# A change to a kernel

A Trainium2 kernel in Tile for eight cores. Each change is traced through the code before it is run; then its result is given, and at the end why.

## The inputs

From the reference program:

~~~python
D_MODEL = 1024
BATCH = 1
SEQ = 128
DEPTH = 1
DEC_BATCH = 1
DEC_SEQ = 1024
PAST_LEN = 128
GRID_W = 64
D_MIX = D_MODEL
WA = D_MIX // 2
HEAD_A = 64
HA = WA // HEAD_A
WB = D_MIX - WA
HB = 8
BW = WB // HB
R_W = 64
R_A = 64
R_G = 128
D_FF = 2816
CONV_B = 4
CONV_B_LEFT = 2
CONV_F = 3
CONV_F_LEFT = 1
LRU_C = 8.0
N_DIR = 2
EPS = 1e-6
LNX_EPS = 64e-5
KK_EPS = 1e-12
DECAY_SCALE = 0.6065306597126334
P_IN = 3 * WA + R_W + R_A + R_G + 2 * WB
SPLITS = (WA, 2 * WA, 3 * WA, 3 * WA + R_W, 3 * WA + R_W + R_A, 3 * WA + R_W + R_A + R_G,
          3 * WA + R_W + R_A + R_G + WB)
kernel_name = 'hybrid_rwkv7_rglru_prefix_diffusion_step'
~~~

## The kernel

This version passes the check below. Parts that the changes do not touch are left out, as marked.

~~~python
import numpy as np
import ml_dtypes
import concourse.bass as bass
import concourse.tile as tile
from concourse import mybir
from concourse.libnrt import PhysicalAddress, get_dma_mask_from_physical, logical_to_physical_core_id
F32 = mybir.dt.float32
BF16 = mybir.dt.bfloat16
AF = mybir.ActivationFunctionType
OP = mybir.AluOpType
C8 = ("core_a", "core_b", "hbm")
GROUPS = [list(range(8))]
D = 1024
NT = 9
T = 1152
NCH = 18
NCOL = 150
DFF = 2816
NF = 22
DECAY = 0.6065306597126334
RANGES = [(0, 512), (512, 512), (1024, 128)]
# ... lines 22 to 49 left out
        same = (s // (2 * m)) == (t // (2 * m))
# ... lines 51 to 57 left out
    same = (p // 64) == (q // 64)
# ... lines 59 to 63 left out
def _halo():
    col = np.ones((8, NCOL))
# ... lines 66 to 69 left out
def kernel(tc, ins, outs, dbg=None):
    nc = tc.nc
    pid = nc.partition_id()
    V, S, G, PE = nc.vector, nc.scalar, nc.gpsimd, nc.tensor
    def mm(out, lhsT, rhs, start=True, stop=True, **k):
        return PE.matmul(out, lhsT=lhsT, rhs=rhs, start=start, stop=stop, **k)
    cst_np = _constants()
    cst_d = nc.inline_tensor(cst_np, name="cst_tab")
    halo_d = nc.inline_tensor(_halo(), name="halo_tab")
    import contextlib
# ... lines 80 to 88 stand in the diff
        cst = per.tile([128, cst_np.shape[1]], BF16, name="cst")
        o = 0
        def take(n):
            nonlocal o
# ... lines 93 to 95 left out
        ident = take(128)
# ... lines 97 to 100 left out
        dup = take(128)
        cen = take(64)
# ... lines 103 to 105 left out
        halo = per.tile([128, NCOL], BF16, name="halo")
        ar = stack.enter_context(tc.sbuf_pool(name="ar", bufs=1))
        def at(kb, shape, dt, name):
            return ar.tile(shape, dt, name=name, offset=int(kb * 1024))
# ... lines 110 to 117 left out
        modT = per.tile([128, 48, 2], F32, name="modT")
# ... lines 119 to 122 left out
        fst = per.tile([128, 66], BF16, name="fst")
# ... lines 124 to 146 left out
        hdup = lambda r0, ap: G.dma_start(out=vc[r0:r0 + 8, :].rearrange("h (d c) -> h d c", d=2),
                                          in_=ap.unsqueeze(1).to_broadcast([8, 2, 64]))
        S.dma_start(out=vq[0:8, :], in_=rows(ins["c"][0, :]))
        S.dma_start(out=vq[8:16, :], in_=rows(ins["c_ctx"][:]))
# ... lines 151 to 153 left out
        nc.sync.dma_start(out=xo[:], in_=ins["x_sample"][0])
        load_win(nc.sync, 1536, 1792)
        G.dma_start(out=xp[:], in_=ins["x_prompt"][0, bass.ds(pid * 16, 16), :])
# ... lines 157 to 162 stand in the diff
        nc.sync.dma_start(out=wupf[0:64], in_=ins["rw_w_up"][0].rearrange("d r c -> r d c"))
        nc.sync.dma_start(out=wupf[64:65].rearrange("p d c -> p (d c)"), in_=ins["rw_w0"][0].flatten().unsqueeze(0))
        nc.sync.dma_start(out=aupf[64:128], in_=ins["rw_a_up"][0].rearrange("d r c -> r d c"))
        wz = per.tile([128, 512], BF16, name="wz")
        V.memset(wz[:], 0.0)
        def warm(n, w=512):
            q = pt([128, 512])
            for _ in range(n):
# ... lines 171 to 179 stand in the diff
        XW = at(153, [65, 144], BF16, "XW")
        V.memset(XW[64:65, :], 1.0)
        V.memset(vd[:], 0.0)
# ... lines 183 to 186 left out
        PE.transpose(q[:], vq[:], ident[0:16, 0:16])
        warm(6)
        S.activation(sgc[:], q[:], AF.Sigmoid)
# ... lines 190 to 194 left out
        with tc.issue_after(i_sc.ins):
            S.activation(junk[:], xo[:], AF.Square, accum_out=ssum[:, 0:1])
# ... lines 197 to 200 left out
            for h in range(2):
                mm(qm[h][0:2, 0:384], scT[:, :, k], wm[:, k, h * 384:(h + 1) * 384], start=(k == 0), stop=(k == 7))
        i_mr0 = V.tensor_copy(mrow[:, 0:384], qm[0][0:2, 0:384])
# ... lines 204 to 211 stand in the diff
                gate(win[0:1, 0, c0:c0 + 1], mrow[0:1, 383:384])
                gate(win[0:1, 0, c0:c0 + 1], mrow[0:1, 767:768])
                load_win(nc.sync, c0, c0 + 512)
# ... lines 215 to 219 left out
            for c_ in (0, 1):
                G.tensor_scalar(rstd[:, c_:c_ + 1], ssum[:, c_:c_ + 1], 1.0 / D, 1e-6, OP.mult, OP.add)
                G.tensor_tensor(rstd[:, c_:c_ + 1], rstd[:, c_:c_ + 1], cpow[:, 0:1], OP.pow)
# ... lines 223 to 225 left out
            for k in range(8):
                PE.transpose(q[:, k, :], xn[:, k * 128:(k + 1) * 128], ident)
# ... lines 228 to 242 left out
            cc.wait_inc(cc.sems[0], inc, acquire=[mall[:]])
# ... lines 244 to 256 left out
        gaw = per.tile([64, 2, 128], BF16, name="gaw")
# ... lines 258 to 262 left out
        s0 = per.tile([128, 64], BF16, name="s0")
# ... lines 264 to 285 left out
        a2 = per.tile([128, 8, 2], F32, name="a2")
# ... lines 287 to 297 left out
        oV, oP, oG, oE, oKt, oKh, oR, oK, oB, oBh, oXB, NS = 0, 144, 192, 258, 260, 388, 516, 644, 772, 900, 1028, 1172
        src = at(163.5, [128, 8, NS], BF16, "src")
        ad = at(82, [128, 8, NS], BF16, "ad")
        asp = at(154, [16, 8, 194], BF16, "asp")
        adp = per.tile([128, 194], BF16, name="adp")
# ... lines 303 to 348 left out
        for h0, n in ((0, 3), (3, 3), (6, 2)):
# ... lines 350 to 359 left out
        with tc.issue_after(i_sig.ins):
            i_set = S.preload_act_table_set("natural_log_exp_and_others")
# ... lines 362 to 365 left out
        def cums(h):
            with tc.issue_after(i_set.ins):
# ... lines 368 to 371 left out
                S.activation(E[:, h, 0:3, :], q[:], AF.Exp, scale=-DECAY)
                S.activation(E[:, h, 3, :], q[:, 0, :], AF.Exp, scale=DECAY)
        def norm(i):
            with tc.issue_after(i_set.ins):
                sl = slice(i * 384, (i + 1) * 384)
                q = pt([128, 384])
                mm(q[:], bones, flat(SQ)[:, sl])
                S.activation(flat(NRM)[:, sl], q[:], AF.Ln, bias=ekk[:, 0:1])
                S.activation(flat(NRM)[:, sl], flat(NRM)[:, sl], AF.Exp, scale=-0.5)
        V.tensor_tensor(KD[:], Kc[:], KA[:], OP.mult)
        V.tensor_scalar(nA[:], As[:], -1.0, None, OP.mult)
        for h in range(0, 8, 2):
            cums(h)
            cums(h + 1)
# ... lines 386 to 391 stand in the diff
        sm = lambda t_: t_[:, :, 0:128]
        G.tensor_tensor(src[:, :, oKh:oKh + 128], sm(KD), E[:, :, 2, :], OP.mult)
        V.tensor_tensor(src[:, :, oK:oK + 128], sm(KK), E[:, :, 1, :], OP.mult)
        V.tensor_tensor(src[:, :, oB:oB + 128], sm(AKK), E[:, :, 3, :], OP.mult)
        V.tensor_tensor(src[:, :, oKt:oKt + 128], sm(KD), E[:, :, 3, :], OP.mult)
        V.tensor_tensor(src[:, :, oBh:oBh + 128], sm(AKK), E[:, :, 2, :], OP.mult)
        for i, t_ in enumerate((KK, KD, AKK)):
            G.tensor_copy(src[:, :, oP + 16 * i:oP + 16 * i + 16], t_[:, :, 128:144])
        G.tensor_copy(src[0:64, :, oE:oE + 2], E[0:64, :, 0, 63:128:64])
        G.tensor_copy(src[64:128, :, oE:oE + 2], E[64:128, :, 0, 0:128:64])
        G.memset(src[:, :, oG + 65:oG + 66], 0.0)
        G.memset(asp[:, :, 193:194], 0.0)
        q = pt([128, 512])
        mm(q[:], SGs[:, 0:128], gupf[:])
        V.tensor_copy(src[:, :, oG:oG + 64], hd(q[:]))
# ... lines 407 to 409 left out
        with tc.collective(replica_groups=GROUPS, shared_outs=[ad[:], adp[:]], sems=4) as cc:
            def a2a(sem, lo, hi):
                return cc.remote_dma_broadcast_einops(ad[:, :, lo:hi], src[:, :, lo:hi], remote_sem=sem, rearrange="R p S f -> S p R f")
            def xg_proj(h):
                q = pt([128, 2, 144])
                for m in range(2):
                    for k in range(8):
                        mm(q[0:64, m, :], wsl[:, k, 28 + h + m, :], hT[:, k, :], start=(k == 0), stop=(k == 7))
# ... lines 418 to 424 stand in the diff
                i_r2 = S.copy(R2[:, h0:h0 + n, :], q[:, 0:n, :])
            V.tensor_tensor(src[:, :, oR:oR + 128], sm(R2), E[:, :, 0, :], OP.mult)
            V.tensor_tensor(RB[:], R2[:], KD[:], OP.mult)
            with tc.issue_after(i_r2.ins):
                i_gset = S.preload_act_table_set("gelu_apprx_tanh_and_others")
            inc0 = a2a(cc.sems[0], oE, oR)
            xg_proj(0)
# ... lines 432 to 438 stand in the diff
                mm(qb[:, 0, h:h + 1], RB[:, h, 0:128], tabs[:, 2, h:h + 1])
            for h in range(8):
                mm(qb[0:16, 1, h:h + 1], RB[:, h, 128:144], tabs[:, 2, h:h + 1])
            V.tensor_copy(src[:, :, oG + 64:oG + 65], qb[:, 0, :].unsqueeze(2))
            V.tensor_copy(asp[:, :, 192:193], qb[0:16, 1, :].unsqueeze(2))
            inc2 = a2a(cc.sems[2], 0, oE)
            inc2 += cc.remote_dma_broadcast_einops(adp[:], asp[:], remote_sem=cc.sems[2], rearrange="R p S f -> S (R p) f")
            pf = per.tile([128, 16], F32, name="pf")
            q = pt([128, 16], BF16)
            PE.transpose(q[:], vd[:], ident[0:16, 0:16])
            V.tensor_copy(pf[:], q[:])
            q = pt([128, 256], BF16)
            PE.transpose(q[:, 0:104], va[0:104, :], ident[0:104, 0:104])
            PE.transpose(q[:, 104:192], vb[0:88, :], ident[0:88, 0:88])
            V.tensor_copy(vecT[:, 0:192], q[:, 0:192])
            adaln(a2, 32, 88)
            V.memset(xoT[:], 0.0)
            q = pt([128, 8, 128], BF16)
            for k in range(8):
                PE.transpose(q[:, k, :], xo[:, k * 128:(k + 1) * 128], ident)
# ... lines 459 to 461 left out
            for k in range(8):
                PE.transpose(q[:, k, :], xq[:, k * 128:(k + 1) * 128], ident[0:18, 0:18])
            V.tensor_copy(xoT[:, :, 131:149], q[:])
            diag = per.tile([64, 4, 128], BF16, name="diag")
            for j in range(4):
# ... lines 467 to 482 stand in the diff
            prm = at(148, [128, 7, 128], BF16, "prm")
            Ep = at(166, [128, 4, 128], BF16, "Ep")
            XBp = at(149.75, [64, 128], BF16, "XBp")
            w16 = lambda t_: t_.rearrange("p (r t) -> p r t", t=16)
            q = pt([128, 3, 128])
# ... lines 488 to 511 stand in the diff
                    return ad[pd, c // 2, o + (c % 2) * 64:o + (c % 2) * 64 + 64]
                return prm[pd, PIX[o], (c - 16) * 64:(c - 15) * 64]
            def opn2(c, pd):
                if c < 16:
                    return ad[pd, c // 2, oR:oR + 256].rearrange("p (a s) -> p a s", a=2)[:, ::-1, (c % 2) * 64:(c % 2) * 64 + 64]
                return prm[pd, 0:2, (c - 16) * 64:(c - 15) * 64]
            def rview(c0, n):
                if c0 < 16:
                    return ad[:, c0 // 2:(c0 + n) // 2, oR:oR + 128].rearrange("p r (h s) -> p r h s", h=2)
                return prm[:, 1:2, :].rearrange("p r (h s) -> p r h s", h=2)
            MBB = at(104, [128, NCH, 3, 64], BF16, "MBB")
            AK = at(110.75, [128, NCH, 2, 64], BF16, "AK")
            RHS = at(115.25, [128, NCH, 2, 64], BF16, "RHS")
            XX = at(119.75, [128, NCH, 2, 64], BF16, "XX")
            KH = at(124.25, [128, NCH, 64], BF16, "KH")
            V2 = at(126.5, [128, NCH, 64], BF16, "V2")
            WU = at(128.75, [128, NCH, 2, 64], BF16, "WU")
            QG = at(133.25, [128, NCH, 2, 64], BF16, "QG")
            DG = at(137.75, [128, NCH, 64], BF16, "DG")
            AKr = at(140, [128, NCH, 2, 64], BF16, "AKr")
            Pm = at(144.5, [128, NCH, 64], BF16, "Pm")
            VT = at(146.75, [128, NT, 64], BF16, "VT")
            QUAD = [(0, 4), (12, 4), (4, 4), (8, 4), (16, 2)]
            mku = mk.bitcast(mybir.dt.uint16).rearrange("p (l a s) -> p l a s", l=6, a=2)
# ... lines 536 to 541 stand in the diff
                        mm(q[pd, ci], opn(oB, c0 + ci, pd), opn2(c0 + ci, pd))
                V.tensor_tensor(MBB[:, c0:c0 + n, 0:2, :], q[:, 0:n], mbc(n), OP.mult)
                V.copy_predicated(XX[:, c0:c0 + n, 1, :], mku[:, 0, 1, :].unsqueeze(1).to_broadcast([128, n, 64]), q[:, 0:n, 0, :])
                q = pt([128, 4, 64])
                for ci in range(n):
                    for pd in dsl:
                        mm(q[pd, ci, :], opn(oK, c0 + ci, pd), opn(oB, c0 + ci, pd))
                V.copy_predicated(XX[:, c0:c0 + n, 0, :], mku[:, 0, 0, :].unsqueeze(1).to_broadcast([128, n, 64]), q[:, 0:n, :])
            def place(rows, psrc, t0, n, mul, eng=None):
                def put(o_, a_):
                    if eng is S:
                        S.copy(o_, a_)
                    else:
                        V.tensor_copy(o_, a_)
                if t0 < 1024:
                    d0 = t0 // 128
                    for hh in range(2):
                        o_ = ysrc[rows, d0:d0 + n // 128, 1 + 65 * hh:65 + 65 * hh]
                        a_ = psrc.rearrange("p (j h w) -> p j h w", h=2, w=64)[:, :, hh, :]
                        if mul is None:
                            put(o_, a_)
                        else:
                            V.tensor_tensor(o_, a_, mul[:, :, 64 * hh:64 * hh + 64], OP.mult)
                else:
                    if mul is None:
                        put(ypr[rows, 1:129], psrc)
                    else:
                        V.tensor_tensor(w16(ypr[rows, 1:129]), w16(psrc), mul, OP.mult)
                    for d in range(8):
                        G.tensor_copy(ysrc[rows, d, 131:149], ypr[rows, 16 * d:16 * d + 18])
# ... lines 572 to 613 stand in the diff
            for d in range(2):
                e0 = 63 if d == 0 else 0
                for hh in range(2):
                    G.tensor_scalar(DG[dsl[d], 16 + hh, :], eye64[dsl[d]], Ep[dsl[d], 0, e0 + 64 * hh:e0 + 64 * hh + 1], None, OP.mult)                     if False else G.tensor_tensor(DG[dsl[d], 16 + hh, :], eye64[dsl[d]],
                                                      Ep[dsl[d], 0, e0 + 64 * hh:e0 + 64 * hh + 1].to_broadcast([64, 64]), OP.mult)
            q = pt([128, NT, 64], BF16)
            for j in range(NT):
                v_ = ad[64:128, j, oV:oV + 128] if j < 8 else prm[64:128, 6, :]
                PE.transpose(q[:, j, :], v_, ident[64:128, 64:128])
            S.copy(VT[:], q[:])
            GG = at(176, [128, NT, 64], BF16, "GG")
            ZG = at(177.25, [128, NT, 64], BF16, "ZG")
            lb = lambda i, n: lnx[:, i:i + 1, :].to_broadcast([128, n, 64])
            for sl, n, g_, b_ in ((slice(0, 8), 8, ad[:, :, oG:oG + 64], ad[:, :, oG + 64:oG + 65]),
                                  (slice(8, 9), 1, adp[:, 128:192].unsqueeze(1), adp[:, 192:193].unsqueeze(1))):
                G.tensor_tensor(GG[:, sl, :], g_, lb(0, n), OP.mult)
# ... lines 630 to 637 stand in the diff
                        side.pop(0)()
            def s_ak(c0, n):
                q = pt([128, 4, 2, 64])
                for ci in range(n):
# ... lines 642 to 648 stand in the diff
                    for pd in dsl:
                        PE.transpose(q[pd, ci, :], opn(o, c0 + ci, pd), ident[pd, pd])
                S.copy(dst[:, c0:c0 + n], q[:, 0:n, :])
            def s_v(c0, n):
                q = pt([128, 4, 64])
                w_ = cen if c0 < 16 else eye64
                for ci in range(n):
                    for pd in dsl:
                        mm(q[pd, ci, :], opn(oV, c0 + ci, dsl[1]), w_[64:128, :])
                S.copy(V2[:, c0:c0 + n, :], q[:, 0:n, :])
            def s_akv(c0, n):
                q = pt([128, 4, 64])
                for ci in range(n):
                    for pd in dsl:
                        mm(q[pd, ci, :], AK[pd, c0 + ci, 0, :], V2[pd, c0 + ci, :])
                S.copy(RHS[:, c0:c0 + n, 1, :], q[:, 0:n, :])
# ... lines 665 to 672 left out
            for l in range(1, 6):
                for oc in OCT:
                    q = pt([128, 8, 64])
                    for qi, qd in enumerate(oc):
                        c0, n = QUAD[qd]
                        for ci in range(n):
                            for pd in dsl:
                                mm(q[pd, qi * 4 + ci, :], MBB[pd, c0 + ci, 0, :], XX[pd, c0 + ci, 0, :])
                    nn = sum(QUAD[qd][1] for qd in oc)
                    S.copy(Pm[:, oc[0] * 4:oc[0] * 4 + nn, :], q[:, 0:nn, :])
                run_side(3)
                for qd, (c0, n) in enumerate(QUAD):
                    q = pt([128, 4, 2, 64])
                    for ci in range(n):
                        for pd in dsl:
                            if l < 5:
                                mm(q[pd, ci, 0, :], XX[pd, c0 + ci, 1, :], Pm[pd, qd * 4 + ci, :])
                            mm(q[pd, ci, 1, :], Pm[pd, qd * 4 + ci, :], XX[pd, c0 + ci, 1, :])
                    a_ = 0 if l < 5 else 1
                    V.copy_predicated(XX[:, c0:c0 + n, a_:2, :], mku[:, l, a_:2, :].unsqueeze(1).to_broadcast([128, n, 2 - a_, 64]),
# ... lines 693 to 765 stand in the diff
            var = per.tile([128, NT], F32, name="var")
            def epilog(y, js, o0):
                n = len(js)
                so = slice(o0, o0 + n)
                S.activation(ysq[:, so, :], y, AF.Square)
                V.reduce_sum(var[:, so], ysq[:, so, :], axis=mybir.AxisListType.X)
                with tc.issue_after(i_set2.ins):
                    S.activation(var[:, so], var[:, so], AF.Ln, scale=1.0 / 64, bias=ekk[:, 1:2])
                    S.activation(var[:, so], var[:, so], AF.Exp, scale=-0.5)
                runs = []
                for i, j in enumerate(js):
# ... lines 777 to 782 left out
                V.tensor_tensor(T1[:, so, :], T1[:, so, :], var[:, so].unsqueeze(2).to_broadcast([128, n, 64]), OP.mult)
                for i, j, m in runs:
                    V.tensor_tensor(YB[:, o0 + i:o0 + i + m, :], T1[:, o0 + i:o0 + i + m, :], ZG[:, j:j + m, :], OP.add)
                q = pt([128, 8, 128], BF16)
                for i in range(n):
# ... lines 788 to 854 stand in the diff
            step(13)
            step(14)
            yq(yb, 0, 0)
            yq(yb, 3, 7)
            Yp = per.tile([128, 1, 64], F32, name="Yp")
            mup = per.tile([128, 1], F32, name="mup")
            V.reduce_sum(mup[:], yp[:, 0, :], axis=mybir.AxisListType.X)
            V.tensor_scalar(mup[:], mup[:], 1.0 / 64, None, OP.mult)
            V.tensor_scalar(Yp[:, 0, :], yp[:, 0, :], mup[:], None, OP.subtract)
            epilog(ya[:], (2, 3, 4, 5), 0)
            epilog(Yp[:], (8,), 8)
            epilog(yb[:], (0, 1, 6, 7), 4)
            inc += cc.remote_dma_broadcast_einops(ymix[0:64], ysrc[0:64], remote_sem=cc.sems[0], rearrange="R p S f -> S p R f")
            inc_s = cc.remote_dma_broadcast_einops(fsall[:], fst[:], remote_sem=cc.sems[1], repeat="R p f -> S p R f")
# ... lines 869 to 876 left out
                    load_wu(5 + i // 2, ysrc[0:1, 7:8, 1:2])
            warm(14)
# ... lines 879 to 884 stand in the diff
        lnfD = at(177.75, [128, 8, 128], BF16, "lnfD")
        rs = per.tile([128, NCOL], F32, name="rs")
        for k in range(8):
            G.tensor_tensor(lnfD[:, k, :], ident, vecT[:, 96 + k:97 + k].to_broadcast([128, 128]), OP.mult)
        for b0, n in ((0, 3), (3, 3), (6, 1), (7, 1)):
            q = pt([128, 3, NCOL])
            sl = slice(b0, b0 + n)
# ... lines 892 to 894 left out
            V.tensor_tensor(x1[:, sl, :], q[:, 0:n, :], gt[:, 0, sl, :], OP.mult)
            V.tensor_tensor(x1[:, sl, :], x1[:, sl, :], xoT[:, sl, :], OP.add)
            S.activation(sq[:, sl, :], x1[:, sl, :], AF.Square)
            (G if n == 3 else V).tensor_tensor(h2[:, sl, :], x1[:, sl, :], gt[:, 1, sl, :], OP.mult)
# ... lines 899 to 944 left out
        first = [[pt([128, NCOL]) for h in range(2)] for i in range(3)]
# ... lines 946 to 974 left out
        def to_rank0(cc, sem, dst, fo, store):
            for arm in tc.SwitchCoreId([mybir.EngineType.Pool, mybir.EngineType.SP]):
# ... lines 977 to 980 left out
                pa = PhysicalAddress.from_phys(phys(0), node_id=arm.node_id_4)
                cc.remote_dma(dst(rank), fo, remote_sem=sem, pid=pa.pnc, routing_id=pa.rid, dma_engine_mask=mask(rank))
                if rank == 0:
                    cc.wait_inc(sem, sum(bin(mask(r)).count("1") for r in range(8)), acquire=[dst(slice(0, 8))])
# ... lines 985 to 1014 left out
        with tc.collective(replica_groups=GROUPS, shared_outs=[fallA[0][:], fallA[1][:], fallB[:]], sems=3) as cc:
# ... lines 1016 to 1025 left out
            for hf in range(2):
# ... lines 1027 to 1030 left out
                to_rank0(cc, cc.sems[hf], lambda r: fallA[hf][:, r, :], fina[hf][:], store_a)
# ... lines 1032 to 1039 left out
            to_rank0(cc, cc.sems[2], lambda r: fallB[:, r, :], finb[:], store_b)
~~~

## The check

Each version is built for the chip and then run in the instruction-level simulator with its race detector on. The run must end, and the outputs must be finite and agree with the reference within bounds. A version can fail by a data race, a semaphore race, a deadlock, NaN or inf, wrong values, a read of memory that it has not written, or a refusal by the build. The simulator fills memory that was never written with NaN and refuses most reads of bytes that still belong to an earlier tile. Tile gives a tile its slot at its first write; tiles of one tag take their slots in the order in which the code first writes them, while other ready work may be reordered; a deadlock over slots is found when the kernel is built.

## Change 1, to the kernel above

~~~diff
--- before.py
+++ after.py
@@ -80,9 +80,19 @@
     stack = contextlib.ExitStack()
     with stack:
         per = stack.enter_context(tc.sbuf_pool(name="per", bufs=1))
-        ps = stack.enter_context(tc.psum_pool(name="ps", bufs=8))
+        phase = contextlib.ExitStack()
+        stack.enter_context(phase)
+        ps = phase.enter_context(tc.psum_pool(name="ps", bufs=8))
+        psl = None
+        def psum_phase(name, n, nl):
+            nonlocal ps, psl
+            phase.close()
+            ps = phase.enter_context(tc.psum_pool(name=name, bufs=n))
+            psl = phase.enter_context(tc.psum_pool(name=name + "l", bufs=nl)) if nl else None
         def pt(shape, dt=F32, name="b"):
             return ps.tile(shape, dt, name=name, tag="b")
+        def plt(shape, dt=F32):
+            return psl.tile(shape, dt, name="l", tag="l")
         def dump(name, ap):
             if dbg is not None:
                 dbg(nc, name, ap)
@@ -157,6 +167,9 @@
         G.dma_start(out=vc[0:48, :], in_=rows(ins["b_mod"][0, :]))
         G.dma_start(out=vc[48:56, :].rearrange("h (d c) -> h d c", d=2), in_=ins["rw_a0"][0].rearrange("d (h c) -> h d c", c=64))
         G.dma_start(out=vc[56:64, :], in_=rows(ins["ln1_g"][0, :]))
+        lamc = per.tile([128, 1], BF16, name="lamc")
+        with nc.allow_non_contiguous_dma(reason="one parameter column"):
+            G.dma_start(out=lamc[:], in_=ins["lru_lam"][0].rearrange("d c -> (d c)").unsqueeze(1))
         hdup(64, ins["rw_k_k"][0].rearrange("(h c) -> h c", c=64))
         hdup(72, ins["rw_k_a"][0].rearrange("(h c) -> h c", c=64))
         hdup(80, ins["rw_r_k"][0])
@@ -171,9 +184,10 @@
                 mm(q[:, 0:w], wz[:, 0:128], wz[:, 0:w])
         cpow = per.tile([128, 16], F32, name="cpow")
         V.memset(cpow[:], -0.5)
-        ekk = per.tile([128, 2], F32, name="ekk")
+        ekk = per.tile([128, 3], F32, name="ekk")
         V.memset(ekk[:, 0:1], 1e-12)
         V.memset(ekk[:, 1:2], 64e-5)
+        V.memset(ekk[:, 2:3], 1e-30)
         ssum = per.tile([128, 2], F32, name="ssum")
         rstd = per.tile([128, 2], F32, name="rstd")
         V.memset(ssum[:], 1.0)
@@ -204,8 +218,9 @@
         i_mr = S.copy(mrow[:, 384:768], qm[1][0:2, 0:384])
         with tc.issue_after(i_mr0.ins):
             V.scalar_tensor_tensor(xnp[:], xp[:], 1.0, xp[:], OP.mult, OP.mult, accum_out=ssum[0:16, 1:2])
+        gate_eng = [V]
         def gate(dst, dep):
-            V.tensor_copy(dst, dep)
+            gate_eng[0].tensor_copy(dst, dep)
         with tc.collective(replica_groups=GROUPS, shared_outs=[mall[:]], sems=1) as cc:
             inc = cc.remote_dma_broadcast_einops(mall[:], mrow[:], remote_sem=cc.sems[0], repeat="R p f -> S (R p) f")
             for c0 in (512, 0, 1024, 1792, 2304):
@@ -386,6 +401,15 @@
             headproj(src[:, h:h + 2, oV:oV + 144], h, 0, 16, V)
             if h:
                 norm(h // 2 - 1)
+        sp = per.tile([128, 4], F32, name="sp")
+        V.scalar_tensor_tensor(sp[:, 0:1], lamc[:], -1.0, lamc[:], OP.mult, OP.min)
+        with tc.issue_after(i_set.ins):
+            S.activation(sp[:, 1:2], sp[:, 0:1], AF.Exp)
+            S.activation(sp[:, 1:2], sp[:, 1:2], AF.Ln, bias=1.0)
+        V.tensor_scalar(sp[:, 0:1], lamc[:], -1.0, 0.0, OP.mult, OP.max)
+        V.tensor_tensor(sp[:, 0:1], sp[:, 0:1], sp[:, 1:2], OP.add)
+        V.tensor_scalar(sp[:, 1:2], sp[:, 0:1], -8.0, None, OP.mult)
+        V.tensor_scalar(sp[:, 2:3], sp[:, 0:1], 8.0, None, OP.mult)
         for sl in (slice(0, 4), slice(4, 8)):
             V.tensor_tensor(KK[:, sl], KK[:, sl], NRM[:, sl], OP.mult)
         V.tensor_tensor(AKK[:], nA[:], KK[:], OP.mult)
@@ -418,7 +442,7 @@
                         mm(q[64:128, m, :], wsl[:, k, 36 + h + m, :], hT[:, k, :], start=(k == 0), stop=(k == 7))
                 V.tensor_copy(src[0:64, h:h + 2, oXB:oXB + 144], q[0:64])
                 with tc.issue_after(i_gset.ins):
-                    S.activation(src[64:128, h:h + 2, oXB:oXB + 144], q[64:128], AF.Gelu_apprx_tanh)
+                    return S.activation(src[64:128, h:h + 2, oXB:oXB + 144], q[64:128], AF.Gelu_apprx_tanh)
             for h0, n in ((0, 3), (3, 3), (6, 2)):
                 q = pt([128, 3, 144])
                 mm(q[:, 0:n, :], dup[0:64, :], src[0:64, h0:h0 + n, oV:oV + 144])
@@ -432,7 +456,9 @@
             xg_proj(2)
             inc1 = a2a(cc.sems[1], oR, oXB)
             xg_proj(4)
-            xg_proj(6)
+            i_g6 = xg_proj(6)
+            with tc.issue_after(i_g6.ins):
+                i_ln2 = S.preload_act_table_set("natural_log_exp_and_others")
             inc3 = a2a(cc.sems[3], oXB, NS)
             qb = pt([128, 2, 8])
             for h in range(8):
@@ -467,16 +493,19 @@
                 for hh in range(2):
                     V.tensor_scalar(diag[:, j, hh * 64:(hh + 1) * 64], eye64[0:64, :], pf[0:64, 9 + j:10 + j], None, OP.mult)
             warm(16)
-            cc.wait_inc(cc.sems[0], inc0, acquire=[ad[:]])
-            cc.wait_inc(cc.sems[1], inc1, acquire=[ad[:]])
-            cc.wait_inc(cc.sems[2], inc2, acquire=[ad[:], adp[:]])
-            cc.wait_inc(cc.sems[3], inc3, acquire=[ad[:]])
+            cc.wait_inc(cc.sems[0], inc0, acquire=[ad[:, :, oE:oR]])
+            cc.wait_inc(cc.sems[1], inc1, acquire=[ad[:, :, oR:oXB]])
+            cc.wait_inc(cc.sems[2], inc2, acquire=[ad[:, :, 0:oE], adp[:]])
+            cc.wait_inc(cc.sems[3], inc3, acquire=[ad[:, :, oXB:NS]])
+        gate_eng[0] = G
         gate(wo[0:1, 0, 0:1], ad[0:1, 0, 0:1])
         gate(wo[64:65, 0, 0:1], ad[64:65, 0, 0:1])
         nc.sync.dma_start(out=wo[0:64], in_=ins["w_out"][0, 0:512, :].rearrange("(r p) d -> p r d", p=64))
         nc.sync.dma_start(out=wo[64:128], in_=ins["w_out"][0, 512:1024, :].rearrange("(r p) d -> p r d", p=64))
         for i in range(6):
             load_wu(i, ad[0:1, 0:1, 0:1])
+        gate_eng[0] = V
+        psum_phase("pm", 7, 1)
         gbs = lambda t0, n: ad[64:128, t0 // 128:(t0 + n) // 128, oXB:oXB + 128] if t0 < 1024 else ad[64:128, :, oXB + 128:oXB + 144]
         with tc.collective(replica_groups=GROUPS, shared_outs=[ymix[:], fsall[:]], sems=2) as cc:
             dsl = [slice(0, 64), slice(64, 128)]
@@ -488,24 +517,9 @@
             qf = q[:].rearrange("p a b -> p (a b)")
             mm(qf[0:64, :], adp[:, 0:64], trif)
             mm(qf[64:128, :], adp[:, 64:128], trib)
-            S.activation(Ep[:, 0:3, :], q[:], AF.Exp, scale=-DECAY)
-            S.activation(Ep[:, 3, :], q[:, 0, :], AF.Exp, scale=DECAY)
-            sp = per.tile([128, 4], F32, name="sp")
-            V.scalar_tensor_tensor(sp[:, 0:1], pf[:, 7:8], -1.0, pf[:, 7:8], OP.mult, OP.min)
-            S.activation(sp[:, 1:2], sp[:, 0:1], AF.Exp)
-            S.activation(sp[:, 1:2], sp[:, 1:2], AF.Ln, bias=1.0)
-            V.tensor_scalar(sp[:, 0:1], pf[:, 7:8], -1.0, 0.0, OP.mult, OP.max)
-            V.tensor_tensor(sp[:, 0:1], sp[:, 0:1], sp[:, 1:2], OP.add)
-            V.tensor_scalar(sp[:, 1:2], sp[:, 0:1], -8.0, None, OP.mult)
-            V.tensor_scalar(sp[:, 2:3], sp[:, 0:1], 8.0, None, OP.mult)
-            q = pt([128, 128])
-            mm(q[:], dup[0:64, :], ad[0:64, :, oV + 128:oV + 144])
-            V.tensor_tensor(prm[:, 1, :], q[:], Ep[:, 0, :], OP.mult)
-            pk, pd_, pa = (ad[:, :, oP + 16 * i:oP + 16 * i + 16] for i in range(3))
-            for idx, a_, e_ in ((0, pk, 1), (2, pa, 3), (3, pd_, 3), (4, pa, 2), (5, pd_, 2)):
-                V.tensor_tensor(w16(prm[:, idx, :]), a_, w16(Ep[:, e_, :]), OP.mult)
-            V.tensor_copy(w16(prm[64:128, 6, :]), ad[64:128, :, oV + 128:oV + 144])
-            V.tensor_copy(w16(XBp[:]), ad[0:64, :, oXB + 128:oXB + 144])
+            with tc.issue_after(i_ln2.ins):
+                S.activation(Ep[:, 0:3, :], q[:], AF.Exp, scale=-DECAY)
+                i_ep = S.activation(Ep[:, 3, :], q[:, 0, :], AF.Exp, scale=DECAY)
             PIX = {oK: 0, oR: 1, oB: 2, oKt: 3, oBh: 4, oKh: 5, oV: 6}
             def opn(o, c, pd):
                 if c < 16:
@@ -536,6 +550,15 @@
             V.tensor_copy(XX[:].rearrange("p c a s -> p (c a) s"), eye64.unsqueeze(1).to_broadcast([128, 2 * NCH, 64]))
             mbc = lambda n: mask.rearrange("p (a s) -> p a s", a=2).unsqueeze(1).to_broadcast([128, n, 2, 64])
             for c0, n in QUAD:
+                if c0 == 16:
+                    q = pt([128, 128])
+                    mm(q[:], dup[0:64, :], ad[0:64, :, oV + 128:oV + 144])
+                    V.tensor_tensor(prm[:, 1, :], q[:], Ep[:, 0, :], OP.mult)
+                    pk, pd_, pa = (ad[:, :, oP + 16 * i:oP + 16 * i + 16] for i in range(3))
+                    for idx, a_, e_ in ((0, pk, 1), (2, pa, 3), (3, pd_, 3), (4, pa, 2), (5, pd_, 2)):
+                        V.tensor_tensor(w16(prm[:, idx, :]), a_, w16(Ep[:, e_, :]), OP.mult)
+                    V.tensor_copy(w16(prm[64:128, 6, :]), ad[64:128, :, oV + 128:oV + 144])
+                    V.tensor_copy(w16(XBp[:]), ad[0:64, :, oXB + 128:oXB + 144])
                 q = pt([128, 4, 2, 64])
                 for ci in range(n):
                     for pd in dsl:
@@ -572,42 +595,6 @@
             ypr = per.tile([128, 130], BF16, name="ypr")
             V.memset(ysrc[:], 0.0)
             V.memset(ypr[:], 0.0)
-            XC = at(64, [128, T], BF16, "XC")
-            for t0, n in RANGES:
-                q = pt([128, 512])
-                if t0 < 1024:
-                    q3 = q[:].rearrange("p (r h w) -> p r h w", h=2, w=64)
-                    x3 = ad[0:64, t0 // 128:t0 // 128 + 4, oXB:oXB + 128].rearrange("p r (h w) -> p r h w", h=2)
-                    w = 64
-                else:
-                    q3 = q[:, 0:128].unsqueeze(1)
-                    x3 = XBp[:].unsqueeze(1)
-                    w = 128
-                for idx, j in enumerate((2, 0, 1, 3)):
-                    s_ = j - 2
-                    lo, hi = max(0, -s_), w - max(0, s_)
-                    if w == 64:
-                        mm(q3[:, :, :, lo:hi], diag[:, j, :], x3[:, :, :, lo + s_:hi + s_], start=(idx == 0), stop=(idx == 3), skip_group_check=True)
-                    else:
-                        mm(q3[:, :, lo:hi], diag[:, j, :], x3[:, :, lo + s_:hi + s_], start=(idx == 0), stop=(idx == 3), skip_group_check=True)
-                S.activation(XC[:, t0:t0 + n], q[:, 0:n], AF.Identity, bias=pf[:, 4:5])
-            RG = at(66.25, [128, T], BF16, "RG")
-            IG = at(68.5, [128, T], BF16, "IG")
-            for gi, dst in ((0, RG), (1, IG)):
-                for t0, n in RANGES:
-                    q = pt([128, 512])
-                    mm(q[:, 0:n], gaw[:, gi, :], XC[0:64, t0:t0 + n])
-                    S.activation(dst[:, t0:t0 + n], q[:, 0:n], AF.Sigmoid, bias=pf[:, 5 + gi:6 + gi])
-            AL = at(70.75, [128, T], F32, "AL")
-            TH = at(75.25, [128, T], BF16, "TH")
-            S.activation(TH[:], RG[:], AF.Tanh, scale=sp[:, 2:3])
-            S.activation(AL[:], RG[:], AF.Exp, scale=sp[:, 1:2])
-            A2 = at(77.5, [128, T], BF16, "A2")
-            S.activation(A2[:], AL[:], AF.Square)
-            V.scalar_tensor_tensor(A2[:], A2[:], 1.0, TH[:], OP.add, OP.mult)
-            i_sq = S.activation(A2[:], A2[:], AF.Sqrt)
-            with tc.issue_after(i_sq.ins):
-                i_set2 = S.preload_act_table_set("natural_log_exp_and_others")
             for hh in range(2):
                 G.tensor_tensor(DG[:, hh:16:2, :], eye64.unsqueeze(1).to_broadcast([128, 8, 64]),
                                 ad[:, :, oE + hh:oE + hh + 1].to_broadcast([128, 8, 64]), OP.mult)
@@ -630,8 +617,50 @@
                 G.tensor_tensor(ZG[:, sl, :], VT[:, sl, :], b_.to_broadcast([128, n, 64]), OP.mult)
                 G.tensor_tensor(ZG[:, sl, :], ZG[:, sl, :], lb(1, n), OP.add)
                 G.tensor_tensor(ZG[:, sl, :], ZG[:, sl, :], g_, OP.mult)
+            ST = at(163.75, [128, 16, 64], BF16, "ST")
+            q = pt([128, 64])
+            for pd in dsl:
+                mm(q[pd, :], s0[pd, :], cen[pd, :])
+            V.tensor_copy(ST[0:64, 0, :], q[0:64, :])
+            S.copy(ST[64:128, 15, :], q[64:128, :])
+            def wuqg(c0, n):
+                q = pt([128, 4, 128])
+                for ci in range(n):
+                    for pd in dsl:
+                        mm(q[pd, ci, :], XX[pd, c0 + ci, 1, :], RHS[pd, c0 + ci].rearrange("p a s -> p (a s)"))
+                S.copy(WU[:, c0:c0 + n].rearrange("p c a s -> p c (a s)"), q[:, 0:n, :])
+                q = pt([128, 4, 2, 64])
+                for ci in range(n):
+                    for pd in dsl:
+                        mm(q[pd, ci], WU[pd, c0 + ci, 0, :], MBB[pd, c0 + ci, 1:3])
+                V.tensor_tensor(QG[:, c0:c0 + n, 1, :], DG[:, c0:c0 + n, :], q[:, 0:n, 1, :], OP.add)
+                V.tensor_tensor(QG[:, c0:c0 + n, 0, :].rearrange("p (r h) s -> p r h s", h=2), rview(c0, n),
+                                q[:, 0:n, 0, :].rearrange("p (r h) s -> p r h s", h=2), OP.add)
+            HB = {}
+            def hterm(bank, slot, cf, cb, first):
+                for d, c in ((0, cf), (1, cb)):
+                    pd = dsl[d]
+                    mm(HB[bank, d][pd, slot, :], KH[pd, c, :], V2[pd, c, :], start=first, stop=False, skip_group_check=True)
+                    mm(HB[bank, d][pd, slot, :], MBB[pd, c, 2, :], WU[pd, c, 1, :], start=False, stop=False, skip_group_check=True)
+            def step(k):
+                for d, c in ((0, k), (1, 15 - k)):
+                    mm(HB[k // 8, d][dsl[d], k % 8, :], QG[dsl[d], c, 1, :], ST[dsl[d], c, :], start=False, stop=True, skip_group_check=True)
+                V.tensor_copy(ST[0:64, k + 1, :], HB[k // 8, 0][0:64, k % 8, :])
+                S.copy(ST[64:128, 14 - k, :], HB[k // 8, 1][64:128, k % 8, :])
+            def yout(q, slot, j, first):
+                for par in range(2):
+                    c = 2 * j + par
+                    ob = q[dsl[par], slot, :]
+                    mm(ob, AK[:, c, 1, :], V2[:, c, :], start=first, stop=False, skip_group_check=True)
+                    mm(ob, MBB[:, c, 1, :], WU[:, c, 1, :], start=False, stop=False, skip_group_check=True)
+            def yq(q, slot, j):
+                for par in range(2):
+                    c = 2 * j + par
+                    ob = q[dsl[par], slot, :]
+                    mm(ob, QG[:, c, 0, :], ST[:, c, :], start=False, stop=True, skip_group_check=True)
             OCT = [(0, 1), (2, 3), (4,)]
             side = []
+            i_ak = None
             def run_side(n=1):
                 for _ in range(n):
                     if side:
@@ -642,7 +671,8 @@
                     for pd in dsl:
                         mm(q[pd, ci], opn(oKt, c0 + ci, pd), opn2(c0 + ci, pd))
                 S.copy(AKr[:, c0:c0 + n], q[:, 0:n])
-                G.tensor_tensor(AK[:, c0:c0 + n], AKr[:, c0:c0 + n], mbc(n), OP.mult)
+                nonlocal i_ak
+                i_ak = G.tensor_tensor(AK[:, c0:c0 + n], AKr[:, c0:c0 + n], mbc(n), OP.mult)
             def s_tr(o, dst, c0, n):
                 q = pt([128, 4, 64], BF16)
                 for ci in range(n):
@@ -693,73 +723,84 @@
                                       q[:, 0:n, a_:2, :])
                     if qd % 2:
                         run_side()
+                    if l == 5 and qd:
+                        if qd == 1:
+                            run_side(len(side))
+                        wuqg(*QUAD[qd - 1])
                 run_side()
-            run_side(len(side))
-            V.tensor_tensor(IG[:], IG[:], XC[:], OP.mult)
-            V.tensor_tensor(IG[:], IG[:], A2[:], OP.mult)
+            wuqg(*QUAD[4])
+            XC = at(64, [128, T], BF16, "XC")
+            for t0, n in RANGES:
+                q = plt([128, 512])
+                if t0 < 1024:
+                    q3 = q[:].rearrange("p (r h w) -> p r h w", h=2, w=64)
+                    x3 = ad[0:64, t0 // 128:t0 // 128 + 4, oXB:oXB + 128].rearrange("p r (h w) -> p r h w", h=2)
+                    w = 64
+                else:
+                    q3 = q[:, 0:128].unsqueeze(1)
+                    x3 = XBp[:].unsqueeze(1)
+                    w = 128
+                for idx, j in enumerate((2, 0, 1, 3)):
+                    s_ = j - 2
+                    lo, hi = max(0, -s_), w - max(0, s_)
+                    if w == 64:
+                        mm(q3[:, :, :, lo:hi], diag[:, j, :], x3[:, :, :, lo + s_:hi + s_], start=(idx == 0), stop=(idx == 3), skip_group_check=True)
+                    else:
+                        mm(q3[:, :, lo:hi], diag[:, j, :], x3[:, :, lo + s_:hi + s_], start=(idx == 0), stop=(idx == 3), skip_group_check=True)
+                S.activation(XC[:, t0:t0 + n], q[:, 0:n], AF.Identity, bias=pf[:, 4:5])
+            RG = at(66.25, [128, T], BF16, "RG")
+            IG = at(68.5, [128, T], BF16, "IG")
+            AL = at(70.75, [128, T], F32, "AL")
+            TH = at(75.25, [128, T], BF16, "TH")
+            A2 = at(77.5, [128, T], BF16, "A2")
+            LN = at(171.25, [128, T], F32, "LN")
+            with tc.issue_after(i_ep.ins):
+                for gi, dst in ((0, RG), (1, IG)):
+                    for t0, n in RANGES:
+                        q = plt([128, 512])
+                        mm(q[:, 0:n], gaw[:, gi, :], XC[0:64, t0:t0 + n])
+                        i_th = S.activation(dst[:, t0:t0 + n], q[:, 0:n], AF.Sigmoid, bias=pf[:, 5 + gi:6 + gi])
+                with tc.issue_after(i_th.ins):
+                    for t0, n in RANGES:
+                        i_th = S.activation(TH[:, t0:t0 + n], RG[:, t0:t0 + n], AF.Tanh, scale=sp[:, 2:3])
+                with tc.issue_after(i_th.ins):
+                    i_set2 = S.preload_act_table_set("natural_log_exp_and_others")
+                with tc.issue_after(i_set2.ins):
+                    for t0, n in RANGES:
+                        ts = slice(t0, t0 + n)
+                        S.activation(AL[:, ts], RG[:, ts], AF.Exp, scale=sp[:, 1:2])
+                        G.tensor_tensor(IG[:, ts], IG[:, ts], XC[:, ts], OP.mult)
+                        S.activation(A2[:, ts], AL[:, ts], AF.Square)
+                        V.scalar_tensor_tensor(LN[:, ts], A2[:, ts], 1.0, TH[:, ts], OP.add, OP.mult)
+                        S.activation(LN[:, ts], LN[:, ts], AF.Ln, bias=ekk[:, 2:3])
+                        S.activation(A2[:, ts], LN[:, ts], AF.Exp, scale=0.5)
+                        V.tensor_tensor(IG[:, ts], IG[:, ts], A2[:, ts], OP.mult)
             HL = at(167, [128, T], BF16, "HL")
-            V.tensor_tensor_scan(HL[0:64, 0:1024], AL[0:64, 0:1024], IG[0:64, 0:1024], pf[0:64, 8:9], OP.mult, OP.add)
-            V.tensor_tensor_scan(HL[64:128, 1023::-1], AL[64:128, 1023::-1], IG[64:128, 1023::-1], pf[64:128, 8:9], OP.mult, OP.add)
-            V.tensor_tensor_scan(HL[0:64, 1024:1152], AL[0:64, 1024:1152], IG[0:64, 1024:1152], 0.0, OP.mult, OP.add)
-            V.tensor_tensor_scan(HL[64:128, 1151:1023:-1], AL[64:128, 1151:1023:-1], IG[64:128, 1151:1023:-1], 0.0, OP.mult, OP.add)
+            h0, h1 = slice(0, 64), slice(64, 128)
+            V.tensor_tensor_scan(HL[h0, 0:512], AL[h0, 0:512], IG[h0, 0:512], pf[h0, 8:9], OP.mult, OP.add)
+            V.tensor_tensor_scan(HL[h1, 1023:511:-1], AL[h1, 1023:511:-1], IG[h1, 1023:511:-1], pf[h1, 8:9], OP.mult, OP.add)
+            V.tensor_tensor_scan(HL[h0, 512:1024], AL[h0, 512:1024], IG[h0, 512:1024], HL[h0, 511:512], OP.mult, OP.add)
+            V.tensor_tensor_scan(HL[h1, 511::-1], AL[h1, 511::-1], IG[h1, 511::-1], HL[h1, 512:513], OP.mult, OP.add)
+            V.tensor_tensor_scan(HL[h0, 1024:1152], AL[h0, 1024:1152], IG[h0, 1024:1152], 0.0, OP.mult, OP.add)
+            V.tensor_tensor_scan(HL[h1, 1151:1023:-1], AL[h1, 1151:1023:-1], IG[h1, 1151:1023:-1], 0.0, OP.mult, OP.add)
             dump("HL", HL[:])
             V.tensor_copy(fst[0:64, 64:65], HL[0:64, 1151:1152])
             V.tensor_copy(fst[64:128, 64:65], HL[64:128, 1024:1025])
             V.memset(fst[:, 65:66], 0.0)
             for t0, n in RANGES:
-                q = pt([128, 512])
+                q = plt([128, 512])
                 mm(q[64:128, 0:n], eye64, HL[:, t0:t0 + n])
                 place(slice(64, 128), q[64:128, 0:n], t0, n, gbs(t0, n))
             for i in (6, 7):
                 load_wu(i, HL[0:1, 0:1].unsqueeze(1))
             inc = cc.remote_dma_broadcast_einops(ymix[64:128], ysrc[64:128], remote_sem=cc.sems[0], rearrange="R p S f -> S p R f")
-            ST = at(144.5, [128, 16, 64], BF16, "ST")
-            q = pt([128, 64])
-            for pd in dsl:
-                mm(q[pd, :], s0[pd, :], cen[pd, :])
-            V.tensor_copy(ST[0:64, 0, :], q[0:64, :])
-            S.copy(ST[64:128, 15, :], q[64:128, :])
             gt = at(152.5, [128, 4, 8, NCOL], BF16, "gt")
-            for i, src_ in enumerate((modT[:, 16:24, :], a2[:], modT[:, 24:32, :], modT[:, 40:48, :])):
-                G.tensor_tensor(gt[:, i, :, 0:131], halo[:, 0:131].unsqueeze(1).to_broadcast([128, 8, 131]),
+            with tc.issue_after(i_ak.ins):
+              for i, src_ in enumerate((modT[:, 16:24, :], a2[:], modT[:, 24:32, :], modT[:, 40:48, :])):
+                  G.tensor_tensor(gt[:, i, :, 0:131], halo[:, 0:131].unsqueeze(1).to_broadcast([128, 8, 131]),
                                 src_[:, :, 0:1].to_broadcast([128, 8, 131]), OP.mult)
-                G.tensor_tensor(gt[:, i, :, 131:NCOL], halo[:, 131:NCOL].unsqueeze(1).to_broadcast([128, 8, NCOL - 131]),
+                  G.tensor_tensor(gt[:, i, :, 131:NCOL], halo[:, 131:NCOL].unsqueeze(1).to_broadcast([128, 8, NCOL - 131]),
                                 src_[:, :, 1:2].to_broadcast([128, 8, NCOL - 131]), OP.mult)
-            def wuqg(c0, n):
-                q = pt([128, 4, 128])
-                for ci in range(n):
-                    for pd in dsl:
-                        mm(q[pd, ci, :], XX[pd, c0 + ci, 1, :], RHS[pd, c0 + ci].rearrange("p a s -> p (a s)"))
-                S.copy(WU[:, c0:c0 + n].rearrange("p c a s -> p c (a s)"), q[:, 0:n, :])
-                q = pt([128, 4, 2, 64])
-                for ci in range(n):
-                    for pd in dsl:
-                        mm(q[pd, ci], WU[pd, c0 + ci, 0, :], MBB[pd, c0 + ci, 1:3])
-                V.tensor_tensor(QG[:, c0:c0 + n, 1, :], DG[:, c0:c0 + n, :], q[:, 0:n, 1, :], OP.add)
-                V.tensor_tensor(QG[:, c0:c0 + n, 0, :].rearrange("p (r h) s -> p r h s", h=2), rview(c0, n),
-                                q[:, 0:n, 0, :].rearrange("p (r h) s -> p r h s", h=2), OP.add)
-            HB = {}
-            def hterm(bank, slot, cf, cb, first):
-                for d, c in ((0, cf), (1, cb)):
-                    pd = dsl[d]
-                    mm(HB[bank, d][pd, slot, :], KH[pd, c, :], V2[pd, c, :], start=first, stop=False, skip_group_check=True)
-                    mm(HB[bank, d][pd, slot, :], MBB[pd, c, 2, :], WU[pd, c, 1, :], start=False, stop=False, skip_group_check=True)
-            def step(k):
-                for d, c in ((0, k), (1, 15 - k)):
-                    mm(HB[k // 8, d][dsl[d], k % 8, :], QG[dsl[d], c, 1, :], ST[dsl[d], c, :], start=False, stop=True, skip_group_check=True)
-                V.tensor_copy(ST[0:64, k + 1, :], HB[k // 8, 0][0:64, k % 8, :])
-                S.copy(ST[64:128, 14 - k, :], HB[k // 8, 1][64:128, k % 8, :])
-            def yout(q, slot, j, first):
-                for par in range(2):
-                    c = 2 * j + par
-                    ob = q[dsl[par], slot, :]
-                    mm(ob, AK[:, c, 1, :], V2[:, c, :], start=first, stop=False, skip_group_check=True)
-                    mm(ob, MBB[:, c, 1, :], WU[:, c, 1, :], start=False, stop=False, skip_group_check=True)
-            def yq(q, slot, j):
-                for par in range(2):
-                    c = 2 * j + par
-                    ob = q[dsl[par], slot, :]
-                    mm(ob, QG[:, c, 0, :], ST[:, c, :], start=False, stop=True, skip_group_check=True)
             YB = at(178.5, [128, NT, 64], BF16, "YB")
             T1 = at(179.75, [128, NT, 64], BF16, "T1")
             ysq = at(170, [128, NT, 64], BF16, "ysq")
@@ -788,67 +829,60 @@
                     PE.transpose(q[0:64, i, :], YB[:, o0 + i, :], ident)
                 for i, j, m in runs:
                     place(slice(0, 64), q[0:64, i:i + m, :].rearrange("p j t -> p (j t)"), j * 128, m * 128, None, S)
-            for c0, n in QUAD[0:2]:
-                wuqg(c0, n)
-            for d in range(2):
-                HB[0, d] = pt([128, 8, 64])
-            for k in range(4):
-                hterm(0, k, k, 15 - k, k == 0)
-            step(0)
-            wuqg(*QUAD[2])
-            step(1)
-            wuqg(*QUAD[3])
-            step(2)
-            for k in range(4, 8):
-                hterm(0, k, k, 15 - k, False)
-            step(3)
-            wuqg(*QUAD[4])
-            step(4)
             for d in range(2):
                 HB[2, d] = pt([128, 8, 64])
             hterm(2, 0, 16, 17, True)
             hterm(2, 1, 17, 16, False)
-            step(5)
             sfin = per.tile([128, 64], BF16, name="sfin")
             STq = per.tile([128, 2, 64], BF16, name="STq")
             V.memset(STq[0:64, 0, :], 0.0)
             V.memset(STq[64:128, 1, :], 0.0)
             V.tensor_copy(STq[0:64, 1, :], HB[2, 0][0:64, 0, :])
             S.copy(STq[64:128, 0, :], HB[2, 1][64:128, 0, :])
-            for d in range(2):
-                HB[1, d] = pt([128, 8, 64])
-            for k in range(8, 12):
-                hterm(1, k - 8, k, 15 - k, k == 8)
+            for bank in range(2):
+                for d in range(2):
+                    HB[bank, d] = pt([128, 8, 64])
+                for k in range(8 * bank, min(8 * bank + 8, 15)):
+                    hterm(bank, k % 8, k, 15 - k, k % 8 == 0)
+                if bank == 0:
+                    step(0)
+                    for d, c in ((0, 17), (1, 16)):
+                        mm(HB[2, d][dsl[d], 1, :], QG[dsl[d], c, 1, :], STq[dsl[d], 1 - d, :], start=False, stop=True, skip_group_check=True)
+                    step(1)
+                    V.tensor_copy(sfin[0:64, :], HB[2, 0][0:64, 1, :])
+                    S.copy(sfin[64:128, :], HB[2, 1][64:128, 1, :])
+                    step(2)
+            step(3)
+            ya = pt([128, 4, 64])
+            yout(ya, 0, 2, True)
+            yout(ya, 1, 3, False)
+            step(4)
+            yout(ya, 2, 4, False)
+            yout(ya, 3, 5, False)
+            step(5)
+            yp = pt([128, 1, 64])
+            yout(yp, 0, 8, True)
+            for par in range(2):
+                mm(yp[dsl[par], 0, :], QG[:, 16 + par, 0, :], STq[:, par, :], start=False, stop=True, skip_group_check=True)
             step(6)
-            for d, c in ((0, 17), (1, 16)):
-                mm(HB[2, d][dsl[d], 1, :], QG[dsl[d], c, 1, :], STq[dsl[d], 1 - d, :], start=False, stop=True, skip_group_check=True)
-            V.tensor_copy(sfin[0:64, :], HB[2, 0][0:64, 1, :])
-            S.copy(sfin[64:128, :], HB[2, 1][64:128, 1, :])
-            for k in range(12, 15):
-                hterm(1, k - 8, k, 15 - k, False)
             step(7)
-            ya = pt([128, 4, 64])
-            for i in range(4):
-                yout(ya, i, 2 + i, i == 0)
+            q = pt([128, 64], BF16)
+            for pd in dsl:
+                PE.transpose(q[pd, :], sfin[pd, :], ident[pd, pd])
+            S.copy(fst[:, 0:64], q[:])
             step(8)
             yq(ya, 1, 3)
             yq(ya, 2, 4)
             step(9)
-            yp = pt([128, 1, 64])
-            yout(yp, 0, 8, True)
-            for par in range(2):
-                mm(yp[dsl[par], 0, :], QG[:, 16 + par, 0, :], STq[:, par, :], start=False, stop=True, skip_group_check=True)
+            yb = pt([128, 4, 64])
+            yout(yb, 0, 0, True)
+            yout(yb, 1, 1, False)
             step(10)
             yq(ya, 0, 2)
             yq(ya, 3, 5)
             step(11)
-            yb = pt([128, 4, 64])
-            for i, j in enumerate((0, 1, 6, 7)):
-                yout(yb, i, j, i == 0)
-            q = pt([128, 64], BF16)
-            for pd in dsl:
-                PE.transpose(q[pd, :], sfin[pd, :], ident[pd, pd])
-            S.copy(fst[:, 0:64], q[:])
+            yout(yb, 2, 6, False)
+            yout(yb, 3, 7, False)
             step(12)
             yq(yb, 1, 1)
             yq(yb, 2, 6)
@@ -879,6 +913,7 @@
             cc.wait_inc(cc.sems[0], inc, acquire=[ymix[:]])
             cc.wait_inc(cc.sems[1], inc_s, acquire=[fsall[:]])
         dump("ymix", ymix[:])
+        psum_phase("pz", 8, 0)
         x1 = at(161.875, [128, 8, NCOL], F32, "x1")
         sq = at(166.5625, [128, 8, NCOL], BF16, "sq")
         h2 = at(168.90625, [128, 8, NCOL], BF16, "h2")
~~~

### Trace

1. Hunks in order.
 - PSUM pool `ps` moves into an inner `ExitStack`; `psum_phase` and `plt` (tag "l") are added.
 - `lamc` [128,1] BF16 is loaded by a gpsimd DMA from `lru_lam`.
 - `ekk` grows to three columns.
 - `gate` calls through `gate_eng`.
 - `sp` is computed early, from `lamc`.
 - `xg_proj` returns its Gelu; `i_ln2` preloads the exp/ln set.
 - The four `wait_inc` acquires become column ranges of `ad`; the gates go to GpSimd; `psum_phase("pm", 7, 1)` opens.
 - The `prm`/`XBp` writes move into the `QUAD` loop at `c0 == 16`.
 - `XC`, `RG`, `IG`, `AL`, `TH`, `A2` move after the inversion; `LN` at 171.25 is new and Sqrt becomes Ln and Exp.
 - `ST` moves from 144.5 to 163.75; `wuqg`, `hterm`, `step`, `yout`, `yq` are defined earlier.
 - `i_ak` orders the `gt` writes; `wuqg` runs inside level 5.
 - The scans are split; the chain is reordered; `psum_phase("pz", 8, 0)` opens.

2. Pools. `phase.close()` ends `ps`, then 7 + 1 banks open, then 8. Does a PSUM tile outlive its pool? Before "pm" the last printed PSUM values are copied out (`pf`, `vecT`, `xoT`, `src`, `asp`). Before "pz", `ya`, `yb`, `yp` and the `HB` tiles are last used inside the collective, while `first` is allocated after. `pt` reads the rebound `ps` through its closure. Each phase totals 8 banks of 2 KiB. The SBUF pool `ar` was opened after `ps`, but it is in another memory.

3. `lamc`. `lru_lam[0]` is flattened to a column and must hold 128 elements. `pf[:, 7:8]` supplied 128 values for the same use, 64 channels by two directions, consistent with a per-core slice; the lines loading `vd` are left out, so the shape is not visible. If the source is fp32 the DMA casts, and the Trainium skill's DMA page places casts on the GpSimd path, which is used here. `pf` came through BF16 as well, so rounding is alike.

4. `sp`. Column 0 is min(-lam, lam), column 1 is Exp then Ln(1+x), then max(-lam, 0) is added: softplus(-lam), as before. Columns 1 and 2 are scaled by -8 and 8. Both are written before the later TH and AL reads.

5. Acquires. The offsets are oE=258, oR=516, oXB=1028, NS=1172. The sends are 258..516 on sem 0, 516..1028 on sem 1, 0..258 plus `adp` on sem 2, and 1028..1172 on sem 3. The acquires name exactly those ranges. Could a read escape its wait? `opn2` reads 516..772 (sem 1); `opn(oB)` starts at 772 and `oBh` at 900 (sem 1); `oKt` and `oKh` cover 260..516 (sem 0); `oV`, `oP`, `oG` end at 258 (sem 2); the conv reads from 1028 (sem 3). None straddles a range without every part being acquired.

6. Gates on GpSimd copy one SBUF element to SBUF, so no PSUM operand arises. The assignment back to V comes before the `HL` and `ysrc` gates.

7. `prm`. QUAD order is 0, 12, 4, 8, 16. The first four trips use `opn` with c < 16, hence `ad` only. On the last trip `prm` 0..6 and `XBp` are written before `opn(oB, 16, pd)`. Index 6 on rows 64:128 precedes `VT`. `Ep` is complete before `prm` reads it. The later `q = pt(...)` rebinds safely.

8. Arena bytes, in KiB. `ST` takes 2: 163.75..165.75. `Ep` is 166..167, `HL` 167..169.25, `ysq` 170..171.125, `LN` 4.5: 171.25..175.75, `GG` from 176. `gt` is 152.5..161.875. `x1` (161.875..166.5625) is written after the last `ST` read. `src` (163.5..181.8125) is the earlier tenant under `ST` and `LN`, already replaced by `Ep`, `HL` and `GG`; its last readers are the sends before. `ST` no longer overlaps `Pm` (144.5..146.75), which matters since it is now written before `Pm`. `XC`..`A2` keep their offsets and end at 79.75. Any left-out tile at these places is not visible.

9. Level 5. At qd=1, XX for QUAD 0 and 1 is final, `run_side(len(side))` drains everything so `RHS`, `AK`, `KH` and `V2` are traced, then `wuqg(QUAD[0])` runs. At qd=4 QUAD[3] runs, and QUAD[4] follows the loop. The `DG` writes stand earlier. `i_ak` is set before `tc.issue_after(i_ak.ins)`.

10. Gates for the LRU. The single "l" bank: each `plt` tile is written by PE and read by Identity, Sigmoid or `place` before the next is traced, and none of these waits on a later "l" tile. The ACT order edges i_ep → Sigmoid → Tanh → `i_set2` → Exp/Ln point forward, so no cycle. Values: with a = exp(-x), (1+a²)·tanh x = 1-a², so exp(0.5·ln) is the old square root; 1e-30 keeps Ln finite when TH is 0.

11. Scans. Forward covers 0..511 from `pf`, then 512..1023 from `HL[h0, 511:512]`. Backward covers 1023..512, then 511..0 from `HL[h1, 512:513]`. Is a BF16 initial value legal beside the earlier fp32 one? The VectorE page says a [P,1] operand may be read at its own dtype, bf16 included. The same-engine read after write still needs a semaphore, which Tile generates. The bf16 rounding of one carry is no larger than the output's own.

12. Bank count in the chain, 7 slots. HB[2] pair: 2; HB[0] pair: 4. `sfin` reads HB[2] before HB[1] is allocated, so after HB[1] the live count is 4. `ya` and `yp` make 6. HB[0] ends at step 7, before `yb`: HB[1] pair, `ya`, `yp`, `yb` are 5, leaving slots for the epilogue.

13. Accumulation. k=0: slot 0 starts with start=True in its own 64 rows, clearing those quadrants; slots 1..7 then overwrite. All hterms of a bank precede its step matmuls; bank 1 runs k=8..14. `ya` and `yb` start once per half at slot 0. Later starts are in other tiles.

14. `yq` reads. After step 8, forward `ST` reaches 9 and backward reaches 6, so j=3 (6,7) and j=4 (8,9) are ready. After step 10: 11 and 4, for j=2 and j=5. After step 12: 13 and 2, for j=1 and j=6. After step 14: 15 and 0. Each `yout` precedes its `yq`; `sfin` precedes its transpose.

15. No fault was followed to an end. The riskiest new access is the early `ST` write over old `src`, closed by its separate 163.75..165.75 range and Tile's ordering of arena tenants. What stays open is the `lru_lam` shape and unseen arena tenants. The forecast is a pass.

Verdict before the run: it passes the check (chance of passing: 77 in 100).

### Result

The version passed the check.

## Why change 1 passed

A near version deadlocked:

~~~text
concourse.bass_interp.DeadlockException: Deadlock detected!
Tile Pm_1082 (needed by I-1245, InstTensorCopy from kernel.py::712) is waiting for a slot of tag 'offset=147968 bytes=2304 bufs=1 align_bytes=32' of pool 'ar' (bufs=1); live tiles on the bytes of that tag's free slots: ST_1222.
If tiles on the same bytes must be live at the same time, give one of them other bytes, for example with offset= or a larger ring window.
Core 0, ins I-1302, InstMatmult from kernel.py::75 deadlocked waiting for instruction I-1245, InstTensorCopy from kernel.py::712 to complete in instruction I-1302
[cut]
~~~

From that version to this one:

~~~diff
--- before.py
+++ after.py
@@ -618,5 +618,5 @@
                 G.tensor_tensor(ZG[:, sl, :], ZG[:, sl, :], lb(1, n), OP.add)
                 G.tensor_tensor(ZG[:, sl, :], ZG[:, sl, :], g_, OP.mult)
-            ST = at(144.5, [128, 16, 64], BF16, "ST")
+            ST = at(163.75, [128, 16, 64], BF16, "ST")
             q = pt([128, 64])
             for pd in dsl:
~~~

The risky point is the moved `ST`. The change writes it (`V.tensor_copy(ST[0:64, 0, :], q[0:64, :])`) before the inversion loop. Its last reads are still the chain's, up to `yq(yb, 0, 0)` and `yq(yb, 3, 7)`.

`Pm` is first written inside that loop and takes 144.5 to 146.75 KiB: 18 × 64 × 2 = 2304 bytes from byte 147968. These are the offset and size in the message.

The near version's `ST = at(144.5, ...)` covers 144.5 to 146.5. `ST` then holds the bytes when `Pm` asks for them, and the message lists `ST_1222` as the live tile. `ST` can be freed only after `step` and `yq` have read it. Those read `QG`, which `wuqg` builds from `XX`, and the levels compute `XX` from `Pm`. So `Pm` waits for `ST`, and `ST` waits for `Pm`. I-1245, at line 712, is the `S.copy(Pm[:, ...], q[:, 0:nn, :])` of the levels.

`ST = at(163.75, ...)` covers 163.75 to 165.75, clear of `Pm` and ending before `Ep` at 166. In the kernel before the change, `ST` also lay at 144.5, but its first write stood after the last level, when `Pm` was finished.

The deciding rule comes from the message: tiles on the same bytes cannot be live together.

On a chip. No chip run of this version is shown, and a pass in the simulator leaves that open.

The trace in hindsight. The forecast was right. Step 8 decided it: "`ST` no longer overlaps `Pm` (144.5..146.75), which matters since it is now written before `Pm`". It did not spell out the cycle through `QG` and `XX`.

Step 8 has a false clause: `src` "already replaced by `Ep`, `HL` and `GG`". At `ST`'s first write only `Ep` and `GG` of those three have been written; `HL`'s first scan stands after the inversion. Step 15 is also wrong that the "separate 163.75..165.75 range" closes the write over old `src`: that range lies inside `src`'s 163.5..181.8125, so only Tile's ordering closes it. What the range does is keep `ST` apart from `Pm`.

Step 9's claims that `i_ak` is set in time and that after the drain `RHS`, `AK`, `KH` and `V2` are traced rest on left-out lines that fill `side`. Step 3's `lru_lam` shape was a guess. For the simulator the pass settles the shape, the unseen arena tenants, and that `i_ak` was set and those tiles were written in time; it does not show that the drain did it.

To carry over. When a tile at a fixed arena offset gets its first write moved earlier while its last read stays late, check every tile on the same bytes that is now first written in between. If the late read depends on that tile, one of the two must get other bytes as well.
